# A change to a kernel

A Trainium2 kernel in raw Bass. Each change is traced through the code before it is run; then its result is given, and at the end why.

## The inputs

From the reference program:

~~~python
D_MODEL = 2048
BATCH = 1
SEQ = 1024
DEPTH = 1
CHUNK = 64
Q_BLOCK = 128
N_MIXERS = 4
BRANCH = D_MODEL
EPS = 1e-6
NEG_INF = -1e30
DIFF_V_DIM = 256
DIFF_HEADS = BRANCH // DIFF_V_DIM
DIFF_QK_DIM = DIFF_V_DIM // 2
BAND_HEAD_DIM = 64
BAND_HEADS = BRANCH // BAND_HEAD_DIM
BAND_PAST_CHUNKS = 8
BAND_PAST = BAND_PAST_CHUNKS * CHUNK
BAND_LEN = BAND_PAST + CHUNK
REL_CLIP = 256
FOX_HEAD_DIM = 128
FOX_HEADS = BRANCH // FOX_HEAD_DIM
POOL_WINDOWS = (2, 4, 8, 16)
POOL_GROUP = BRANCH // len(POOL_WINDOWS)
kernel_name = "hybrid_interleaved_streaming_encoder"
_drawn_inputs = setup_inputs
def setup_inputs(seed: int = 0) -> dict:
    key = jax.random.key(seed)
    ks = jax.random.split(key, 24)
    f32 = jnp.float32
    def nrm(k, shape, scale):
        return jax.random.normal(k, shape, f32) * scale
    D, W = D_MODEL, BRANCH
    return {
        "x": nrm(ks[0], (BATCH, SEQ, D), 1.0),
        "c": nrm(ks[1], (BATCH, D), 1.0),
        "ada_w": nrm(ks[2], (DEPTH, D, 3 * D), 0.5 * D ** -0.5),
        "ada_b": nrm(ks[3], (DEPTH, 3 * D), 0.02),
        "norm_pre": 1.0 + nrm(ks[4], (DEPTH, D), 0.05),
        "norm_post": 1.0 + nrm(ks[5], (DEPTH, D), 0.05),
        "diff_w_in": nrm(ks[6], (D, 4 * W), D ** -0.5),
        "diff_w_out": nrm(ks[7], (W, D), W ** -0.5),
        "diff_lambda_q1": nrm(ks[8], (DIFF_QK_DIM,), 0.1),
        "diff_lambda_k1": nrm(ks[9], (DIFF_QK_DIM,), 0.1),
        "diff_lambda_q2": nrm(ks[10], (DIFF_QK_DIM,), 0.1),
        "diff_lambda_k2": nrm(ks[11], (DIFF_QK_DIM,), 0.1),
        "diff_subln": 1.0 + nrm(ks[12], (DIFF_V_DIM,), 0.05),
        "band_w_in": nrm(ks[13], (D, 4 * W), D ** -0.5),
        "band_w_out": nrm(ks[14], (W, D), W ** -0.5),
        "band_rel_bias": nrm(ks[15], (BAND_HEADS, 2 * REL_CLIP + 1), 0.5),
        "fox_w_in": nrm(ks[16], (D, 4 * W + FOX_HEADS), D ** -0.5),
        "fox_w_out": nrm(ks[17], (W, D), W ** -0.5),
        "fox_forget_bias": 2.0 + nrm(ks[18], (FOX_HEADS,), 0.5),
        "pool_w_in": nrm(ks[19], (D, 2 * W), D ** -0.5),
        "pool_w_out": nrm(ks[20], (W, D), W ** -0.5),
        "pool_group_w": nrm(ks[21], (len(POOL_WINDOWS), POOL_GROUP, POOL_GROUP), POOL_GROUP ** -0.5),
        "pool_scale": 1.0 + nrm(ks[22], (W,), 0.1),
    }
def setup_inputs(seed=0):
    import zlib
    import numpy as np
    out = dict(_drawn_inputs(seed))
    spreads = {}
    factors = {'norm_pre': 3.249,
     'norm_post': 3.669,
     'diff_lambda_q1': 6.293,
     'diff_lambda_k1': 8.0,
     'diff_lambda_q2': 6.444,
     'diff_lambda_k2': 5.28,
     'diff_subln': 4.149}
    for name, (base, spread) in spreads.items():
        noise = np.random.default_rng([zlib.crc32(name.encode()), seed]).standard_normal(out[name].shape)
        drawn = base * np.exp(spread * noise) if base else spread * noise
        out[name] = __import__('jax').numpy.asarray(drawn.astype(out[name].dtype))
    for name, factor in factors.items():
        out[name] = (out[name] * factor).astype(out[name].dtype)
    return out
~~~

## The kernel

This version passes the check below. Parts that the changes do not touch are left out, as marked.

~~~python
from contextlib import ExitStack
import concourse.bass as bass
from concourse import mybir
F32 = mybir.dt.float32
F32R = mybir.dt.float32r
ALU = mybir.AluOpType
ACT = mybir.ActivationFunctionType
AX = mybir.AxisListType
P = 128
EPS = 1e-6
LAMBDA_INIT = 0.8 - 0.6
MASKED = -1e30
CHUNK = 64
def build(nc, x, c, ada_w, ada_b, norm_pre, norm_post, w_in, w_out, lq1, lk1, lq2, lk2, subln, out):
    _, SEQ, D = x.shape
    VD = subln.shape[0]
    HEADS = D // VD
    KT = D // P
    TT = SEQ // P
    HALF = SEQ // 2
    HT = HALF // P
    QKSCALE = float(lq1.shape[0]) ** -0.5
    TG = D // P
    AC = 512
# ... lines 25 to 28 left out
    KP = KT // 2
    KB = KP // 2
    PARTS_IN = 4
    GP = PARTS_IN * HEADS
    NP = 7
    NA = GP * NP
    NALL = 2 * NA
# ... lines 36 to 38 left out
    P1, P2, P6, P5, P7, P3, P4 = range(NP)
    C11, C12, C22, C21 = range(4)
    BLOCK = {P2: C11, P7: C22, P3: C12, P4: C21}
    ORDER = (C11, C22, C12, C21)
    AT = {P2: 0, P7: 1, P3: 2, P4: 3}
# ... lines 44 to 52 left out
    assert PREP0 + 4 * PREP < NA - 14
    GC = HALF
    GROUPS = D // GC
    OUTS = 2 * GROUPS * KT
    REG = OUTS - KT
    END = [(G + 1) * KT - 1 for G in range(2 * GROUPS)]
    STREAM = list(range(REG - KT)) + [u for k in range(KT) for u in (REG - KT + k, REG + k)]
    POS = {u: n for n, u in enumerate(STREAM)}
    SLOTS = [(1, 1, 1), (1, 1, 1), (1, 1, 1), (1, 1, 1), (1, 1, 2), (2, 2, 2), (2, 2, 2), (2, 2, 2)]
    assert sum(map(sum, SLOTS[:HT])) + SLOTS[HT][0] < KT - 2
# ... lines 63 to 69 stand in the diff
    assert END[EARLY] >= sum(map(sum, SLOTS)) > END[EARLY - 1]
    ctx = ExitStack()
    with ctx:
        def sem(name):
            return ctx.enter_context(nc.semaphore(name))
# ... lines 75 to 84 left out
        ident = at("ident", [P, P], F32)
        mhalf = at("mhalf", [P, TT], F32)
        ones = at("ones", [P, P], F32)
        rows = at("rows", [P, P], F32)
        cols = at("cols", [P, P], F32)
        inv_vd = at("inv_vd", [P, 1], F32)
        eps_c = at("eps_c", [P, 1], F32)
        craw = at("craw", [P, TG], F32)
        cexp = at("cexp", [P, TG], F32)
        cact = at("cact", [P, TG], F32)
        mod = at("mod", [P, 3 * KT], F32)
# ... lines 96 to 107 left out
        blk = [at(f"blk{i}", [P, 2, KB, HALF], F32R) for i in range(4)]
        x1_at = [base[0]]
        e0 = at("e0", [P, 2, KB, HALF], F32R)
        e1 = at("e1", [P, 2, KB, HALF], F32R)
# ... lines 112 to 116 left out
        raw = at("raw", [P, 2, KP, 2 * P], F32)
# ... lines 118 to 122 left out
        sums = at("sums", [P, 4, KB, P], F32)
# ... lines 124 to 126 left out
        mod_row = at("mod_row", [P, AC], F32, [cc_at[0]])
# ... lines 128 to 135 left out
        acc0 = at("acc0", [P, AC], F32, [z5_at[0] - (KB * HALF * 4) // KB])
        slotA = blk
        slotB = [e0, e1] + blk[:5]
# ... lines 139 to 143 left out
        h32 = at("h32", [P, 2, SEQ], F32, h32_at)
# ... lines 145 to 186 left out
        ps = ctx.enter_context(nc.psum_tensor("ps", [P, 8, HALF], F32))
        Y, OB, SC, VX = 2, 3, 4, 7
# ... lines 189 to 191 left out
        h_dr = dram("h_dr", [NP, P, 2, KB, HALF])
# ... lines 193 to 203 left out
        ada_used, row_ok, mod_row_ok = sem("ada_used"), sem("row_ok"), sem("mod_row_ok")
        mod_turned = sem("mod_turned")
        consts = sem("consts")
        cols_t, cols_ok = sem("cols_t"), sem("cols_ok")
        lam_p, lam_mm, lam_e, lam_ok = sem("lam_p"), sem("lam_mm"), sem("lam_e"), sem("lam_ok")
        c_e, c_ok = sem("c_e"), sem("c_ok")
        x_sq, x_ss, x_ms, x_rs, x_sc = sem("x_sq"), sem("x_ss"), sem("x_ms"), sem("x_rs"), sem("x_sc")
        acc_ok, acc_sum, mod_mm, mod_ok = sem("acc_ok"), sem("acc_sum"), sem("mod_mm"), sem("mod_ok")
        mod_sum_ok = sem("mod_sum_ok")
        xT_mm, h_ev, h_sum, h_hi = sem("xT_mm"), sem("h_ev"), sem("h_sum"), sem("h_hi")
        h_lo_p, h_lo_d = sem("h_lo_p"), sem("h_lo_d")
        stg_st = [sem("stg_st0"), sem("stg_st1")]
        blk_in = [sem(f"blk_in{i}") for i in range(NP)]
        gp_ok, gp_mm, gp_cp, gp_st = sem("gp_ok"), sem("gp_mm"), sem("gp_cp"), sem("gp_st")
        raw_in = [sem("raw_in0"), sem("raw_in1")]
        s_ok, w_hi_ok, w_ok = sem("s_ok"), sem("w_hi_ok"), sem("w_ok")
        prod, ev_a, ev_d = sem("prod"), sem("ev_a"), sem("ev_d")
# ... lines 221 to 244 left out
        R_B, R_PRE, R_POST, R_SUB, R_LAM = 0, 3 * KT, 4 * KT, 5 * KT, 5 * KT + 2
# ... lines 246 to 278 left out
        def ada_start(s):
            return ada[:, s % ADA_RING] if s % ADA_RING < 4 else ada_more[:, s % ADA_RING - 4]
# ... lines 281 to 305 left out
        def _(sp):
            def load_ada_start(s):
# ... lines 308 to 310 left out
                src = ada_v[:, 2 * r:2 * r + 2]
                for m in range(2):
                    sp.dma_start(ada_start(s)[:, :, m * 256:(m + 1) * 256],
                                 src[:, :, m * D + ch * 256:m * D + (ch + 1) * 256]).then_inc(ada0_in[s % ADA_RING], 16)
            def load_ada(s):
# ... lines 316 to 321 left out
                src = ada_v[:, 2 * r:2 * r + 2]
                if ch < 8:
                    for m in range(2):
                        sp.dma_start(ada[:, buf, :, m * 256:(m + 1) * 256],
                                     src[:, :, m * D + ch * 256:m * D + (ch + 1) * 256]).then_inc(ada_in[buf], 16)
                else:
                    g = 2 * D + (ch - 8) * AC
                    sp.dma_start(ada[:, buf], src[:, :, g:g + AC]).then_inc(ada_in[buf], 32)
            def load_raw(i):
                if i >= 2:
                    sp.wait_ge(w_ok, NP * (i - 2) + P4 + 1)
                k0, n0 = (i // GP) * KP, group_of(i) * 2 * P
                sp.dma_start(raw[:, i % 2], w_in_v[:, k0:k0 + KP, n0:n0 + 2 * P]).then_inc(raw_in[i % 2], 16)
# ... lines 335 to 339 left out
            def load_partial(i, b):
# ... lines 341 to 345 left out
                src = group_of(i), b
                sp.wait_ge(d_st[buffer_of(*src)], 16 * uses[src])
                sp.dma_start(cc[:, buf], d_dr[src[0], b]).then_inc(d_ld[buf], 16)
            def store(i, pi):
                h, part = head_part(i)
                b, o = BLOCK[pi], AT[pi]
                m, half = (0, 0, 1, 1)[b], (0, 1, 1, 0)[b]
# ... lines 353 to 358 left out
                for s, src in enumerate((ev[:, o], cc_low[:, buf])):
                    if part == 2:
                        dst = v_dr[h * SEQ + half * HALF:h * SEQ + (half + 1) * HALF].rearrange("(t p) s d -> p t s d", p=P)
                        sp.dma_start(dst[:, :, s, m * P:(m + 1) * P],
                                     src.rearrange("p (t d) -> p t d", t=HT).bitcast(F32)).then_inc(stored[o], 16)
                    else:
                        sp.dma_start((q_dr, k_dr)[part][h * 4 + m * 2 + s, :, tok], src.bitcast(F32)).then_inc(stored[o], 16)
            def load_qk(h, qb):
# ... lines 367 to 372 left out
                else:
                    sp.wait_ge(prod, NA)
# ... lines 375 to 397 left out
                a = h * NB + qb
                sp.wait_ge(oz_ok, a + 1)
                for s in range(2):
                    sp.dma_start(oz_dr[s, h * 2:h * 2 + 2, :, qb * P:(qb + 1) * P].rearrange("m p n -> p m n"),
                                 oz[:, s].bitcast(F32)).then_inc(oz_st, 16)
# ... lines 403 to 415 stand in the diff
            def load_x2(t):
                if t == 0:
                    sp.wait_ge(xT_mm, 16)
                sp.dma_start(x2[:, :, t, :], x_v[:, t, KP:KT]).then_inc(x2_in, 16)
            def store_blk(z):
                j, y = divmod(z, NP)
# ... lines 422 to 427 stand in the diff
                    load_raw(i + 2)
                if n >= 2 and (n - 2) % NP in BLOCK:
                    store_partial((n - 2) // NP, (n - 2) % NP)
                if n % 2 == 0 and n // 2 < 64:
                    load_ada(32 + n // 2)
                if n % 4 == 3 and n // 4 < TT:
                    load_x2(n // 4)
                if n == ADA0 + 16 * MODS + 8:
                    sp.wait_ge(gp_cp, 1)
                    sp.dma_start(gp_dr[:, :], gpT[0:KT, :]).then_inc(gp_st, 16)
# ... lines 438 to 443 stand in the diff
                i, pi = divmod(n, NP)
                if n < NA + 2:
                    store_partial((n - 2) // NP, (n - 2) % NP)
                if n == NA + 1:
                    load_partial(GP, C22)
                if n == NA + 2:
                    load_partial(GP, C21)
                if n == NA + 3:
                    load_partial(GP + 1, C11)
                if pi == P3 and i + 2 < 2 * GP:
                    load_raw(i + 2)
                for w in (n - 3, n - 2):
                    if w >= NA and w % NP in BLOCK and w == n - 1 - lag(w):
                        store(*divmod(w, NP))
                for w in (n - 5, n - 4):
                    if w >= NA and w % NP in BLOCK and w == n - 3 - lag(w):
# ... lines 460 to 464 left out
            def load_wo(n):
                if n < OUTS:
# ... lines 467 to 469 left out
                    else:
                        sp.wait_ge(w_ok, NALL - 1)
# ... lines 472 to 474 left out
            def load_oz(half, s, j):
                tok = slice(half * HALF, (half + 1) * HALF)
                kts = slice(j * UK, min((j + 1) * UK, KT - 2))
                sp.dma_start((hT_hi, hT_lo)[s][:, kts, tok].bitcast(F32),
                             oz_dr[s, kts, :, tok].rearrange("k p n -> p k n")).then_inc(oz_ld[half * UNITS + j], 16)
            def load_oz_first(j, s):
                if (j, s) == (UNITS - 1, 1):
                    sp.wait_ge(w_ok, NALL)
                else:
                    at_product = {(0, 1): 0, (1, 1): 1, (0, 0): 2, (1, 0): 3, (2, 0): 4, (3, 0): 5, (2, 1): 6}[j, s]
                    sp.wait_ge(prod, NALL - NP + at_product + 1)
# ... lines 486 to 515 left out
            for qb in range(NB):
                load_v(LH, qb)
                for i in range(3):
# ... lines 519 to 523 left out
                    if i == 0:
# ... lines 525 to 532 left out
                        if qb == 3:
                            sp.wait_ge(prod, NALL)
# ... lines 535 to 586 left out
        def _(pool):
            TTP = nc.gpsimd.tensor_tensor
            nc.gpsimd.memset(ones[:, :], 1.0).then_inc(consts, 1)
            nc.gpsimd.memset(ident[:, :], 0.0).then_inc(consts, 1)
            pool.wait_ge(consts, 2)
            nc.gpsimd.affine_select(out=ident[:, :], in_=ident[:, :], compare_op=ALU.not_equal, fill=1.0,
                                    base=0, pattern=[[-1, P]], channel_multiplier=1).then_inc(consts, 1)
            nc.gpsimd.memset(mhalf[:, :], -0.5).then_inc(consts, 1)
# ... lines 595 to 600 stand in the diff
                TTP(rsx[:, col], ssx[:, 0, col], ssx[:, 1, col], ALU.add).then_inc(x_ss, 1)
                pool.wait_ge(x_ss, t + 1)
# ... lines 603 to 621 stand in the diff
                src = (h32[:, 0, 0:HALF], h32[:, 1, 0:HALF], h32[:, 1, HALF:SEQ],
                       tB[:, 0], tB[:, 1], tB[:, 2], tB[:, 3])[y]
                TTP(stg[:, z % 2, 1], src, stg[:, z % 2, 0].bitcast(F32), ALU.subtract).then_inc(h_lo_p, 1)
            for n in range(NA):
                i, pi = divmod(n, NP)
                if P6 <= pi <= P3:
                    add_w(i + 1, pi - P6)
                w, g = divmod(n - ADA0 - 16, 16)
                if g == 0 and 0 <= w < MODS:
                    pool.wait_ge(acc_ok, 16 * (w + 1))
                    TTP(acc[:, w % 2, 0], acc[:, w % 2, 0], acc[:, w % 2, 1], ALU.add).then_inc(acc_sum, 1)
# ... lines 633 to 635 left out
            def slot(n):
                i, pi = divmod(n, NP)
                if n - 1 >= NA and (n - 1) % NP in BLOCK:
                    f, fp = divmod(n - 1, NP)
                    h, part = head_part(f)
                    if part == 1:
# ... lines 642 to 644 left out
                        TTP(cc_low[:, buf], cc[:, buf], ev[:, o].bitcast(F32), ALU.subtract).then_inc(post_p, 1)
                if P6 <= pi <= P3 and i + 1 < 2 * GP:
                    add_w(i + 1, pi - P6)
            def out_factor(a):
                pool.wait_ge(sq_done, a + 1)
                TTP(oms[:, :], oss[:, :], inv_vd[:, :], ALU.mult).then_inc(pl_mean, 1)
                pool.wait_ge(pl_mean, a + 1)
                TTP(oms[:, :], oms[:, :], eps_c[:, :], ALU.add).then_inc(pl_ms, 1)
                pool.wait_ge(pl_ms, a + 1)
                TTP(orr[:, :], oms[:, :], mhalf[:, 0:1], ALU.pow).then_inc(pl_rs, 1)
# ... lines 655 to 657 left out
                TTP(ofac[:, :], orr[:, :], rinv[:, 0:1], ALU.mult).then_inc(fac_ok, 1)
            for n in range(NA, NA + PARTS_IN * NP):
                slot(n)
            n = NA + PARTS_IN * NP
# ... lines 662 to 670 left out
            for n, tiles in enumerate([slice(0, HT)] + [slice(t, t + 1) for t in range(HT)]):
                pool.wait_ge(yms_ok, n + 1)
                nc.gpsimd.tensor_scalar(yrs[:, tiles], yms[:, tiles], 1.0 / D, EPS, ALU.mult, ALU.add).then_inc(yr1, 1)
                pool.wait_ge(yr1, n + 1)
                TTP(yrs[:, tiles], yrs[:, tiles], mhalf[:, tiles], ALU.pow).then_inc(yrs_ok, 1)
        @block.scalar
        def _(act):
            A = nc.scalar.activation
            act.dma_start(craw[:, :], c[0].rearrange("(p t) -> p t", t=TG)).then_inc(c_in, 16)
            for lo, hi, v in ((R_B, R_PRE, ada_b[0]), (R_PRE, R_POST, norm_pre[0]), (R_POST, R_SUB, norm_post[0]),
# ... lines 681 to 683 left out
            def high_w(m):
                i, pi = divmod(m, NP)
                a, slot_ = raw[:, i % 2], m % RING
                if pi == P1:
                    act.wait_ge(raw_in[i % 2], 16 * (i // 2 + 1))
                if pi in (P5, P6, P7, P3):
                    act.wait_ge(s_ok, 4 * i + (P5, P6, P7, P3).index(pi) + 1)
                src = {P1: a[:, 0::2, 0:P], P2: a[:, 1::2, 0:P], P6: sums[:, 1], P5: sums[:, 0], P7: sums[:, 2],
                       P3: sums[:, 3], P4: a[:, 1::2, P:2 * P]}[pi]
                if m >= RING:
                    act.wait_ge(prod, m - RING + 1)
                A(ring[:, slot_, 0], src, ACT.Copy).then_inc(w_hi_ok, 1)
            act.wait_ge(c_in, 16)
            A(cexp[:, :], craw[:, :], ACT.Exp, scale=-1.0).then_inc(c_e, 1)
            for t in range(TT):
                if t == 1:
                    act.wait_ge(lam_mm, 1)
                    A(lam[:, 0:2], ps[:, OB, P:P + 2], ACT.Exp).then_inc(lam_e, 1)
                act.wait_ge(x_in[t], 32)
                if t:
                    act.wait_ge(x_sq, 2 * t)
                A(junk[:, :].rearrange("p (k c) -> p k c", c=P), x1[:, :, t, :], ACT.Square,
                  accum_out=ssx[:, 0, t:t + 1]).then_inc(x_sq, 1)
                act.wait_ge(x_sq, 2 * t + 1)
                A(junk[:, :], x2s[:, t], ACT.Square, accum_out=ssx[:, 1, t:t + 1]).then_inc(x_sq, 1)
            act.wait_ge(x_sq, 2 * TT)
            def modulate(y):
                js, q = divmod(y, 4)
                k, half = 2 * js + q // 2, q % 2
                if q == 0:
                    act.wait_ge(mod_ok, js + 1)
                    if js:
                        act.wait_ge(h_lo_d, NP * min(js, 4))
                        act.wait_ge(h_sum, 4 * js)
                    if js > 4:
                        act.wait_ge(h_lo_p, NP * (js - 4))
# ... lines 720 to 726 stand in the diff
                b = {P1: C11, P6: C12, P5: C22, P4: C21}[pi]
                buf = buffer_of(i, b)
                act.wait_ge(prod, n + 1)
                if uses[i, b] > 1:
                    act.wait_ge(d_st[buf], 16 * (uses[i, b] - 1))
                A(cc[:, buf], ps[:, bank_of(i, pi)], ACT.Copy, scale=-1.0 if pi == P4 else 1.0).then_inc(ev_a, 1)
            for j in range(4):
                if j in (1, 2):
# ... lines 735 to 741 stand in the diff
                    else:
                        act.wait_ge(h_sum, 4 * j + y - 2)
                    src = (h32[:, 0, 0:HALF], h32[:, 1, 0:HALF], h32[:, 1, HALF:SEQ],
                           tA[:, 0], tA[:, 1], tA[:, 2], tA[:, 3])[y]
                    A(slotA[(P1, P2, P3, P5, P7, P6, P4)[y]][:, 0, j], src, ACT.Copy).then_inc(h_hi, 1)
# ... lines 747 to 756 left out
            def high_blk(z):
                j, y = divmod(z, NP)
                if y == 0:
                    act.wait_ge(h_ev, 4 * (4 + j) + 4)
                if y >= 3:
                    act.wait_ge(h_sum, 4 * (4 + j) + y - 2)
                if z >= 2:
                    act.wait_ge(stg_st[z % 2], 16 * (z // 2))
# ... lines 765 to 778 stand in the diff
                if n:
                    high_w(n + LOOK)
                j, r = divmod(n - PREP0, PREP)
                if 0 <= j < 4 and r < 4:
# ... lines 783 to 792 stand in the diff
                b, o = BLOCK[pi], AT[pi]
                if i > GP:
                    act.wait_ge(stored[o], 32 * (i - GP))
                src = cc[:, buffer_of(i, b)]
                if part == 2:
                    act.wait_ge(vt_mm, 4 * h + o + 1)
                    A(ev[:, o], ps[:, VX], ACT.Copy).then_inc(post_hi, 1)
                else:
                    act.wait_ge(*read_out(i, pi))
                    if part == 3:
                        A(evf[:, o], src, ACT.Tanh, scale=0.5).then_inc(post_hi, 1)
                    else:
                        A(ev[:, o], src, ACT.Copy, scale=QKSCALE if part == 0 else 1.0).then_inc(post_hi, 1)
            def slot_w(n):
                if n == NA:
                    first_out(NA - 1)
                if n + LOOK < NALL:
                    high_w(n + LOOK)
            def posts(n):
                for w in (n - 2, n - 1):
                    if w >= NA and w % NP in BLOCK and w == n - lag(w):
                        post_high(w)
            def exps(h, qb, m):
# ... lines 816 to 819 left out
                A(prob[:, m, 0:n], ps[:, bank:bank + 2].rearrange("p b n -> p (b n)")[:, 0:n], ACT.Exp,
                  bias=nmax[:, m:m + 1], accum_out=lsum[:, m:m + 1]).then_inc(exp_done, 1)
            def oz_high(h, qb):
# ... lines 823 to 830 left out
                A(dst, ozf[:, :, :], ACT.Copy).then_inc(oz_hi_ok, 1)
            def aT_high(h, qb):
                for half, (b, e) in enumerate(halves(qb)):
                    act.wait_ge(t_done, turned(h * NB + qb, half))
                    A(aT_hi[:, b:e], ps[:, SC + half].rearrange("p (n c) -> p n c", c=P)[:, 0:e - b],
                      ACT.Copy).then_inc(at_hi_ok, 1)
            def square(h, qb):
# ... lines 838 to 842 left out
                A(osq[:, :], ps[:, OB, 0:VD], ACT.Square, scale=rinv[:, 0:1], accum_out=oss[:, :]).then_inc(sq_done, 1)
            def before(a):
                return divmod(a - 1, NB)
            def split_next(u):
                n = u + 1
                if n < REG:
                    act.wait_ge(wo_in[POS[n] % 4], (POS[n] // 4 + 1) * 16)
                    if n < 2:
                        act.wait_ge(prod, NALL - 1)
                    else:
                        act.wait_ge(wo_used, n - 1)
                    A(w_hi[:, n % 2], w_raw[:, POS[n] % 4], ACT.Copy).then_inc(wo_hi_ok, 1)
                if REG - KT <= n < REG:
# ... lines 856 to 859 left out
                    A(wl_hi[:, m - REG].rearrange("p (a c) -> p a c", c=P), w_raw[:, POS[m] % 4],
                      ACT.Copy).then_inc(wo_hi_ok, 1)
# ... lines 862 to 886 left out
            def y_square(G, t):
# ... lines 888 to 892 left out
                A(ysq[:, :], ps[:, OUT_BANK[t]], ACT.Square, accum_out=yss[:, t, G % GROUPS:G % GROUPS + 1]).then_inc(yss_ok, 1)
# ... lines 894 to 933 left out
        def _(dve):
            V = nc.vector
            TTV, STT = V.tensor_tensor, V.scalar_tensor_tensor
            dve.wait_ge(c_e, 1)
            V.tensor_scalar(cexp[:, :], cexp[:, :], 1.0, None, ALU.add).then_inc(c_ok, 1)
# ... lines 939 to 941 left out
            TTV(cact[:, :], craw[:, :], cexp[:, :], ALU.mult).then_inc(c_ok, 1)
            dve.wait_ge(cols_t, 1)
            V.tensor_copy(cols[:, 0:R_LAM + 4], ps[:, OB, 0:R_LAM + 4]).then_inc(cols_ok, 1)
            dve.wait_ge(cols_ok, 1)
            TTV(lamp[:, 0:1], cols[:, R_LAM:R_LAM + 1], cols[:, R_LAM + 1:R_LAM + 2], ALU.mult).then_inc(lam_p, 1)
            TTV(lamp[:, 1:2], cols[:, R_LAM + 2:R_LAM + 3], cols[:, R_LAM + 3:R_LAM + 4], ALU.mult).then_inc(lam_p, 1)
            V.tensor_scalar(sub8[:, :], cols[:, R_SUB:R_SUB + 2], (1.0 - LAMBDA_INIT) / 2, None, ALU.mult).then_inc(cols_ok, 1)
            dve.wait_ge(lam_e, 1)
            TTV(lam[:, 2:3], lam[:, 1:2], lam[:, 0:1], ALU.subtract).then_inc(lam_ok, 1)
            dve.wait_ge(lam_ok, 1)
            V.tensor_scalar(lam[:, 3:4], lam[:, 2:3], -LAMBDA_INIT, None, ALU.add).then_inc(lam_ok, 1)
            def low_w(m):
                i, pi = divmod(m, NP)
                a, slot_ = raw[:, i % 2], m % RING
                src = {P1: a[:, 0::2, 0:P], P2: a[:, 1::2, 0:P], P6: sums[:, 1], P5: sums[:, 0], P7: sums[:, 2],
                       P3: sums[:, 3], P4: a[:, 1::2, P:2 * P]}[pi]
                dve.wait_ge(w_hi_ok, m + 1)
                TTV(ring[:, slot_, 1], src, ring[:, slot_, 0].bitcast(F32), ALU.subtract).then_inc(w_ok, 1)
            def block_sums(js, t, which):
                if js > 4 and which == 0:
                    dve.wait_ge(h_lo_p, NP * (js - 4))
                if which == 0:
                    dve.wait_ge(h_ev, 4 * js + 2)
                    i = TTV(t[:, 0], h32[:, 0, 0:HALF], h32[:, 0, HALF:SEQ], ALU.subtract)
                elif which == 1:
                    dve.wait_ge(h_ev, 4 * js + 4)
                    i = TTV(t[:, 1], h32[:, 1, HALF:SEQ], h32[:, 0, HALF:SEQ], ALU.subtract)
                elif which == 2:
                    dve.wait_ge(h_sum, 4 * js + 1)
                    i = STT(t[:, 2], t[:, 0], -1.0, h32[:, 1, HALF:SEQ], ALU.mult, ALU.subtract)
                else:
                    dve.wait_ge(h_sum, 4 * js + 3)
                    i = STT(t[:, 3], t[:, 2], -1.0, h32[:, 1, 0:HALF], ALU.mult, ALU.subtract)
                i.then_inc(h_sum, 1)
            for t in range(TT):
                dve.wait_ge(x_rs, t + 1)
                V.tensor_scalar(x1[:, :, t, :], x1[:, :, t, :], rsx[:, t:t + 1], None, ALU.mult).then_inc(x_sc, 1)
            def rows0(s):
                dve.wait_ge(ada0_in[s % ADA_RING], 32 * (s // ADA_RING + 1))
                for m in range(2):
                    g, src = 2 * (s % 8) + m, ada_start(s)[:, m]
                    if g == 2 * ON_DVE[0]:
                        i = V.tensor_scalar(acc0[:, :], src, cact[:, g:g + 1], None, ALU.mult)
                    else:
                        dve.wait_ge(row_ok, taken(s)[1] - 2 + m)
                        i = STT(acc0[:, :], src, cact[:, g:g + 1], acc0[:, :], ALU.mult, ALU.add)
                    i.then_inc(row_ok, 1)
            dve.wait_ge(x_sq, 2 * TT)
            for ch in range(4):
                if ch in (1, 2):
                    for m in (2 * ch - 2, 2 * ch - 1):
# ... lines 993 to 1000 stand in the diff
                    cols[:, R_PRE + k:R_PRE + k + 2], ALU.mult).then_inc(mod_ok, 1)
                def low_h(y):
                    dve.wait_ge(h_hi, NP * ch + y + 1)
                    src = (h32[:, 0, 0:HALF], h32[:, 1, 0:HALF], h32[:, 1, HALF:SEQ],
                           tA[:, 0], tA[:, 1], tA[:, 2], tA[:, 3])[y]
                    dst = slotA[(P1, P2, P3, P5, P7, P6, P4)[y]]
                    TTV(dst[:, 1, ch], src, dst[:, 0, ch].bitcast(F32), ALU.subtract).then_inc(h_lo_d, 1)
                low_h(0)
# ... lines 1009 to 1027 stand in the diff
                bank, buf = ps[:, bank_of(i, pi)], cc[:, buffer_of(i, b)]
                dve.wait_ge(prod, n + 1)
                dve.wait_ge(ev_a, 4 * i + {P2: 1, P3: 2, P7: 3}[pi])
                if pi == P7:
                    STT(buf, bank, -1.0, buf, ALU.mult, ALU.subtract).then_inc(ev_d, 1)
                else:
                    TTV(buf, bank, buf, ALU.add).then_inc(ev_d, 1)
            def ada_row(w):
                ch, g = divmod(w, 16)
                s = 32 + w // 2
                if w == 0:
                    dve.wait_ge(h_lo_d, 4 * NP)
# ... lines 1040 to 1043 left out
                dst, src = acc[:, ch % 2, g % 2], ada[:, s % 4, w % 2]
                if g < 2:
                    i = V.tensor_scalar(dst, src, cact[:, g:g + 1], None, ALU.mult)
                else:
                    dve.wait_ge(acc_ok, w - 1)
                    i = STT(dst, src, cact[:, g:g + 1], dst, ALU.mult, ALU.add)
                i.then_inc(acc_ok, 1)
            def mod_cols(w):
                dve.wait_ge(mod_mm, w + 1)
                if w < 4:
                    k = 2 * (4 + w)
                    TTV(mod[:, k:k + 2], ps[:, OB, 0:2], cols[:, R_B + k:R_B + k + 2], ALU.add).then_inc(mod_sum_ok, 1)
                    STT(mod[:, KT + k:KT + k + 2], ps[:, OB, 2:4], 1.0,
                        cols[:, R_B + KT + k:R_B + KT + k + 2], ALU.add, ALU.add).then_inc(mod_sum_ok, 1)
                    dve.wait_ge(mod_sum_ok, 2 * (4 + w) + 2)
                    TTV(mod[:, KT + k:KT + k + 2], mod[:, KT + k:KT + k + 2],
                        cols[:, R_PRE + k:R_PRE + k + 2], ALU.mult).then_inc(mod_ok, 1)
                else:
                    k = 2 * KT + 4 * (w - 4)
                    TTV(mod[:, k:k + 4], ps[:, OB, 0:4], cols[:, R_B + k:R_B + k + 4], ALU.add).then_inc(mod_ok, 1)
                    if w == MODS - 1:
                        dve.wait_ge(mod_ok, 4 + MODS)
                        TTV(mod[:, 2 * KT:3 * KT], mod[:, 2 * KT:3 * KT], cols[:, R_POST:R_POST + KT],
                            ALU.mult).then_inc(gp_ok, 1)
            for n in range(NA):
                if n and (n - 1) % NP in (P2, P7, P3):
# ... lines 1070 to 1088 left out
            def take(n):
# ... lines 1090 to 1092 left out
                dve.wait_ge(prod, n + 1)
                if pi in (P1, P6, P5, P4):
                    dve.wait_ge(d_ld[buffer_of(i, b)], 16 * loads[i, b])
                else:
                    dve.wait_ge(ev_d, 3 * GP + NP * (i - GP) + {P2: P1, P7: P5, P3: P6}[pi] + 1)
# ... lines 1098 to 1153 left out
            def oz_low(h, qb):
# ... lines 1155 to 1160 left out
                else:
                    TTV(oz[:, 1], ozf[:, :, :], oz[:, 0].bitcast(F32), ALU.subtract).then_inc(oz_ok, 1)
            def combine(h, qb):
# ... lines 1164 to 1168 left out
                STT(coef[:, :], lsum[:, 0:1], lam[:, 3:4], rinv[:, 1:2], ALU.mult, ALU.mult).then_inc(coef_ok, 1)
                dve.wait_ge(coef_ok, a + 1)
                STT(prob[:, 0, 0:n], prob[:, 1, 0:n], coef[:, 0:1], prob[:, 0, 0:n],
                    ALU.mult, ALU.add).then_inc(comb_done, 1)
            def aT_low(h, qb):
                for half, (b, e) in enumerate(halves(qb)):
                    dve.wait_ge(at_hi_ok, turned(h * NB + qb, half))
# ... lines 1176 to 1211 left out
            def y_scale(G, t):
                half, g = G // GROUPS, G % GROUPS
# ... lines 1214 to 1225 left out
            def y_rms(G, tiles):
                dve.wait_ge(yss_ok, G * HT + tiles.stop)
                V.tensor_reduce(out=yms[:, tiles], in_=yss[:, tiles, :], axis=AX.X, op=ALU.add).then_inc(yms_ok, 1)
            def finish(half, t):
                dve.wait_ge(yrs_ok, 1 + half * (t + 1))
                dve.wait_ge(y_ok, (half + 1) * GROUPS * HT - (HT - 1 - t if half else 0))
                if t == 0:
                    dve.wait_ge(xh_in, (half + 1) * HT * 16)
                if half:
                    tok = slice(t * P, (t + 1) * P)
                    for e in range(PARTS):
                        kts = slice(e * KT // PARTS, (e + 1) * KT // PARTS)
                        y, r = yx[:, kts, tok], x_late[:, kts, tok]
                        STT(r, y, yrs[:, t:t + 1], r, ALU.mult, ALU.add).then_inc(fin, 1)
                else:
                    y, r = y_sb[:, t], x_sb[:, t]
                    STT(r, y, yrs[:, t:t + 1], r, ALU.mult, ALU.add).then_inc(fin, 1)
# ... lines 1243 to 1301 left out
            for v in range(u + 2, REG):
                split_next(v)
                if v < u + 2 + HT:
                    t, n = v - u - 2, EARLY * GC // P
                    dve.wait_ge(y_ok, EARLY * HT)
                    V.tensor_copy(y_sb[:, t, 0:n * P].rearrange("p (k c) -> p k c", c=P),
                                  yx[:, 0:n, HALF + t * P:HALF + (t + 1) * P]).then_inc(y_moved, 1)
# ... lines 1309 to 1314 left out
        def _(pe):
            MM, TR = nc.tensor.matmul, nc.tensor.transpose
            pe.wait_ge(consts, 6)
            pe.wait_ge(rows_in, 8 * 16)
            TR(ps[:, OB, 0:R_LAM + 4], rows[0:R_LAM + 4, :], ident[0:R_LAM + 4, 0:R_LAM + 4]).then_inc(cols_t, 1)
            pe.wait_ge(lam_p, 2)
            MM(ps[:, OB, P:P + 2], ones[:, :], lamp[:, :], start=True, stop=True).then_inc(lam_mm, 1)
            def x_turn(y):
                js, q = divmod(y, 4)
                k, half = 2 * (js % 4) + q // 2, q % 2
# ... lines 1325 to 1360 stand in the diff
                MM(dst, a_hi, b_lo, start=False, stop=False, skip_group_check=True)
                return MM(dst, a_lo, b_hi, start=False, stop=stop, skip_group_check=True)
            def begin(j):
                for pi in EARLY_PRODUCTS:
                    if j == 0:
                        pe.wait_ge(w_ok, pi + 1)
                    pe.wait_ge(h_lo_d, NP * j + start_low(pi))
                    three(ps[:, bank_of(0, pi)], ring[:, pi, 0, j], ring[:, pi, 1, j],
# ... lines 1369 to 1385 stand in the diff
                if pi == P1 and i >= 2:
                    pe.wait_ge(*read_out(i - 2, P4))
                elif pi == P2 and i:
                    pe.wait_ge(*read_out(i - 1, P3))
                elif pi == P6:
                    pe.wait_ge(*read_out(i, P1))
                elif pi == P5:
                    pe.wait_ge(*read_out(i, P2))
                elif pi == P7:
                    pe.wait_ge(*read_out(i, P6))
                elif pi == P3:
                    pe.wait_ge(*read_out(i, P5))
                elif pi == P4:
                    pe.wait_ge(*read_out(i, P7))
                if n == NP:
                    pe.wait_ge(*read_out(0, P3))
                if i == GP:
                    pe.wait_ge(blk_in[pi], 16)
                at_ = (slotA if i < GP else slotB)[pi]
                first = pi in (P1, P2, P5)
                for j in range(KB - 1 if n in EARLY_PRODUCTS else 0, KB):
                    if i == 0:
                        pe.wait_ge(h_lo_d, NP * j + start_low(pi))
                    last = three(ps[:, bank_of(i, pi)], ring[:, n % RING, 0, j], ring[:, n % RING, 1, j],
                                 at_[:, 0, j], at_[:, 1, j], first and j == 0, j == KB - 1)
                last.then_inc(prod, 1)
            for n in range(NA):
                w, g = divmod(n - ADA0 - 16 - 2, 16)
                if g == 0 and 0 <= w < MODS:
                    pe.wait_ge(acc_sum, w + 1)
                    pe.wait_ge(mod_ok, 4 + w)
                    for b in range(4):
                        i = MM(ps[:, OB, b:b + 1], acc[:, w % 2, 0, b * P:(b + 1) * P], ones[:, 0:1], start=True, stop=True)
                    i.then_inc(mod_mm, 1)
                if n == ADA0 + 16 * MODS + 5:
                    pe.wait_ge(gp_ok, 1)
                    TR(ps[0:KT, OB, 0:P], mod[:, 2 * KT:3 * KT], ident[:, :]).then_inc(gp_mm, 1)
                j, r = divmod(n - PREP0, PREP)
                if 0 <= j < 4 and r < 4:
                    x_turn(16 + 4 * j + r)
                product(n)
            def slot(n):
                if n - 2 >= NA and (n - 2) % NP in BLOCK:
# ... lines 1429 to 1505 left out
            def tick(u):
                G, k = divmod(u, KT)
                half = G // GROUPS
                if G % GROUPS == 0 and k % UK == 0:
                    pe.wait_ge(oz_ld[half * UNITS + k // UK], 2 * 16)
                if G % GROUPS == 0 and k == KT - 2:
                    pe.wait_ge(oz7_ok, (half + 1) * HT)
# ... lines 1513 to 1571 left out
~~~

## The check

Each version is built for the chip and then run in the instruction-level simulator with its race detector on. The run must end, and the outputs must be finite and agree with the reference within bounds. A version can fail by a data race, a semaphore race, a deadlock, NaN or inf, wrong values, a read of memory that it has not written, or a refusal by the build. The simulator fills memory that was never written with NaN and refuses most reads of bytes that still belong to an earlier tile.

## Change 1, to the kernel above

~~~diff
--- before.py
+++ after.py
@@ -63,7 +63,8 @@
     PARTS = 4
     EARLY = 2
     OUT_BANK = (0, 1, 2, 7)
-    X_BANK = (3, 5, 6, 7)
+    X_BANK = (5, 6, 7)
+    ROW_BANK = (4, 3)
     EARLY_PRODUCTS = (0, 1, 3)
     ON_DVE = (1, 3, 5)
     ADA_RING = 6
@@ -403,13 +404,13 @@
             def before(a):
                 return divmod(a - 1, NB)
             for t in range(TT):
+                if t == HT:
+                    load_raw(0)
                 sp.dma_start(x1[:, :, t, :], x_v[:, t, 0:KP]).then_inc(x_in[t], 16)
                 sp.dma_start(x2s[:, t], x[0, t * P:(t + 1) * P, D // 2:D]).then_inc(x_in[t], 16)
                 load_ada_start(t)
             for s in range(8, 4 * 8):
                 load_ada_start(s)
-                if s == 11:
-                    load_raw(0)
             sp.wait_ge(*taken(28))
             sp.wait_ge(*taken(29))
             load_raw(1)
@@ -422,6 +423,14 @@
                 sp.wait_ge(h_lo_p, z + 1)
                 op = (P1, P2, P3, P5, P7, P6, P4)[y]
                 sp.dma_start(h_dr[op, :, :, j], stg[:, z % 2].bitcast(F32)).then_inc(stg_st[z % 2], 16)
+            def load_blk(op):
+                if op < 2:
+                    for e in range(2):
+                        sp.wait_ge(stg_st[e], 16 * 14)
+                    sp.wait_ge(xT_mm, 32)
+                else:
+                    sp.wait_ge(prod, NA - NP + op - 1)
+                sp.dma_start(slotB[op][:, :, :, :].bitcast(F32), h_dr[op]).then_inc(blk_in[op], 16)
             for n in range(NA):
                 i, pi = divmod(n, NP)
                 if pi == P3:
@@ -438,6 +447,10 @@
                 j, r = divmod(n - PREP0 - 5, PREP)
                 if 0 <= j < 4 and r < NP:
                     store_blk(j * NP + r)
+                if n in (NA - 22, NA - 20):
+                    load_blk((n - NA + 22) // 2)
+                if n > NA - 6:
+                    load_blk(n - NA + 7)
                 if NA - 3 <= n < NA - 1:
                     load_partial(GP, (C11, C12)[n - NA + 3])
             def slot(n):
@@ -595,6 +608,19 @@
             nc.gpsimd.memset(inv_vd[:, :], 1.0 / VD).then_inc(consts, 1)
             nc.gpsimd.memset(eps_c[:, :], EPS).then_inc(consts, 1)
             pool.wait_ge(consts, 6)
+            def add_w(i, which):
+                if which == 0:
+                    pool.wait_ge(raw_in[i % 2], 16 * (i // 2 + 1))
+                a11, a12 = raw[:, i % 2, 0::2, 0:P], raw[:, i % 2, 1::2, 0:P]
+                a21, a22 = raw[:, i % 2, 0::2, P:2 * P], raw[:, i % 2, 1::2, P:2 * P]
+                if i:
+                    pool.wait_ge(w_ok, NP * (i - 1) + (P5, P6, P7, P3)[which] + 1)
+                if i == 1 and which == 0:
+                    pool.wait_ge(h_lo_d, 3 * NP + 5)
+                if which in (1, 3):
+                    pool.wait_ge(s_ok, 4 * i + (which + 1) // 2)
+                one, two = ((a21, a22), (sums[:, 0], a11), (a11, a21), (sums[:, 1], a12))[which]
+                TTP(sums[:, which], one, two, ALU.add).then_inc(s_ok, 1)
             for t in range(TT):
                 col = slice(t, t + 1)
                 pool.wait_ge(x_sq, 2 * t + 2)
@@ -603,19 +629,8 @@
                 nc.gpsimd.tensor_scalar(rsx[:, col], rsx[:, col], 1.0 / D, EPS, ALU.mult, ALU.add).then_inc(x_ms, 1)
                 pool.wait_ge(x_ms, t + 1)
                 TTP(rsx[:, col], rsx[:, col], mhalf[:, col], ALU.pow).then_inc(x_rs, 1)
-            def add_w(i, which):
-                if which == 0:
-                    pool.wait_ge(raw_in[i % 2], 16 * (i // 2 + 1))
-                a11, a12 = raw[:, i % 2, 0::2, 0:P], raw[:, i % 2, 1::2, 0:P]
-                a21, a22 = raw[:, i % 2, 0::2, P:2 * P], raw[:, i % 2, 1::2, P:2 * P]
-                if i:
-                    pool.wait_ge(w_ok, NP * (i - 1) + (P5, P6, P7, P3)[which] + 1)
-                if which in (1, 3):
-                    pool.wait_ge(s_ok, 4 * i + (which + 1) // 2)
-                one, two = ((a21, a22), (sums[:, 0], a11), (a11, a21), (sums[:, 1], a12))[which]
-                TTP(sums[:, which], one, two, ALU.add).then_inc(s_ok, 1)
-            for which in range(4):
-                add_w(0, which)
+                if t >= HT:
+                    add_w(0, t - HT)
             def low_blk(z):
                 j, y = divmod(z, NP)
                 pool.wait_ge(h_hi, 4 * NP + z + 1)
@@ -720,7 +735,7 @@
                 if js == 4 and q == 0:
                     act.wait_ge(mod_mm, MODS)
                 act.wait_ge(xT_mm, y + 1)
-                A(h32[:, q // 2, half * HALF:(half + 1) * HALF], ps[:, X_BANK[q] if js < 4 else VX], ACT.Identity,
+                A(h32[:, q // 2, half * HALF:(half + 1) * HALF], ps[:, X_BANK[y % 3] if js < 4 else VX], ACT.Identity,
                   scale=mod[:, KT + k:KT + k + 1], bias=mod[:, k:k + 1]).then_inc(h_ev, 1)
             def first_out(n):
                 i, pi = divmod(n, NP)
@@ -735,7 +750,7 @@
                     for m in (2 * j - 2, 2 * j - 1):
                         high_w(m)
                 act.wait_ge(*taken(8 * j + 7))
-                A(mod_row[0:1, :], ps[0:1, SC], ACT.Copy).then_inc(mod_row_ok, 1)
+                A(mod_row[0:1, :], ps[0:1, ROW_BANK[j % 2]], ACT.Copy).then_inc(mod_row_ok, 1)
                 def high_h(y):
                     if y < 3:
                         act.wait_ge(h_ev, 4 * j + (1, 3, 4)[y])
@@ -765,14 +780,6 @@
                 src = (h32[:, 0, 0:HALF], h32[:, 1, 0:HALF], h32[:, 1, HALF:SEQ],
                        tB[:, 0], tB[:, 1], tB[:, 2], tB[:, 3])[y]
                 A(stg[:, z % 2, 0], src, ACT.Copy).then_inc(h_hi, 1)
-            def load_blk(op):
-                if op < 2:
-                    for e in range(2):
-                        act.wait_ge(stg_st[e], 16 * 14)
-                    act.wait_ge(xT_mm, 32)
-                else:
-                    act.wait_ge(prod, NA - NP + op - 1)
-                act.dma_start(slotB[op][:, :, :, :].bitcast(F32), h_dr[op]).then_inc(blk_in[op], 16)
             for n in range(NA):
                 if n > 1 and (n - 1) % NP in (P1, P6, P5, P4):
                     first_out(n - 1)
@@ -783,10 +790,6 @@
                     modulate(16 + 4 * j + r)
                 if 0 <= j < 4 and 4 <= r < 4 + NP:
                     high_blk(j * NP + r - 4)
-                if n in (NA - 22, NA - 20):
-                    load_blk((n - NA + 22) // 2)
-                if n > NA - 6:
-                    load_blk(n - NA + 7)
             def post_high(n):
                 i, pi = divmod(n, NP)
                 h, part = head_part(i)
@@ -993,8 +996,8 @@
                         low_w(m)
                 dve.wait_ge(mod_turned, ch + 1)
                 k = 2 * ch
-                TTV(mod[:, k:k + 2], ps[:, SC, 0:2], cols[:, R_B + k:R_B + k + 2], ALU.add).then_inc(mod_sum_ok, 1)
-                STT(mod[:, KT + k:KT + k + 2], ps[:, SC, 2:4], 1.0,
+                TTV(mod[:, k:k + 2], ps[:, ROW_BANK[ch % 2], 0:2], cols[:, R_B + k:R_B + k + 2], ALU.add).then_inc(mod_sum_ok, 1)
+                STT(mod[:, KT + k:KT + k + 2], ps[:, ROW_BANK[ch % 2], 2:4], 1.0,
                     cols[:, R_B + KT + k:R_B + KT + k + 2], ALU.add, ALU.add).then_inc(mod_sum_ok, 1)
                 dve.wait_ge(mod_sum_ok, 2 * ch + 2)
                 TTV(mod[:, KT + k:KT + k + 2], mod[:, KT + k:KT + k + 2],
@@ -1009,19 +1012,19 @@
                 block_sums(ch, tA, 0)
                 low_h(1)
                 block_sums(ch, tA, 1)
+                low_h(3)
                 if ch < 3:
                     rows0(8 * ch + 8 + ON_DVE[0])
-                low_h(3)
                 block_sums(ch, tA, 2)
                 low_h(2)
+                if ch < 3:
+                    rows0(8 * ch + 8 + ON_DVE[1])
                 low_h(4)
                 block_sums(ch, tA, 3)
                 if ch < 3:
-                    rows0(8 * ch + 8 + ON_DVE[1])
+                    rows0(8 * ch + 8 + ON_DVE[2])
                 low_h(5)
                 low_h(6)
-                if ch < 3:
-                    rows0(8 * ch + 8 + ON_DVE[2])
             def first_out(n):
                 i, pi = divmod(n, NP)
                 b = BLOCK[pi]
@@ -1325,36 +1328,36 @@
                 if js < 4:
                     if y == 0:
                         pe.wait_ge(x_sc, TT)
-                    if y == 0:
-                        pe.wait_ge(cols_ok, 1)
-                        pe.wait_ge(lam_e, 1)
-                    if js:
-                        pe.wait_ge(h_ev, y - 3)
+                    if y >= 3:
+                        pe.wait_ge(h_ev, y - 2)
                 else:
                     if y == 16:
                         pe.wait_ge(x_sc, 2 * TT)
                     pe.wait_ge(h_ev, y)
                 src = x1 if js < 4 else x2
                 for t in range(HT):
-                    i = TR(ps[:, X_BANK[q] if js < 4 else VX, t * P:(t + 1) * P], src[:, k, half * HT + t], ident[:, :])
+                    i = TR(ps[:, X_BANK[y % 3] if js < 4 else VX, t * P:(t + 1) * P], src[:, k, half * HT + t], ident[:, :])
                 i.then_inc(xT_mm, 1)
             def ada_rows(s):
                 ch, r = divmod(s, 8)
                 if s == 0:
                     pe.wait_ge(c_ok, 3)
                 pe.wait_ge(ada0_in[s % ADA_RING], 32 * (s // ADA_RING + 1))
-                if r == 0 and ch:
-                    pe.wait_ge(mod_ok, ch)
+                if s == 8:
+                    pe.wait_ge(cols_ok, 1)
+                    pe.wait_ge(lam_e, 1)
+                if r == 0 and ch >= 2:
+                    pe.wait_ge(mod_ok, ch - 1)
                 for g in (2 * r, 2 * r + 1):
-                    i = MM(ps[0:1, SC], cact[:, g:g + 1], ada_start(s)[:, g % 2], start=g == 0, stop=g == TG - 1)
+                    i = MM(ps[0:1, ROW_BANK[ch % 2]], cact[:, g:g + 1], ada_start(s)[:, g % 2], start=g == 0, stop=g == TG - 1)
                 i.then_inc(ada_used, 1)
             def ada_sum(ch):
                 pe.wait_ge(row_ok, 2 * len(ON_DVE) * ch)
-                MM(ps[0:1, SC], ones[:, 0:1], acc0[:, :], start=False, stop=False)
+                MM(ps[0:1, ROW_BANK[ch % 2]], ones[:, 0:1], acc0[:, :], start=False, stop=False)
             def mod_turn(ch):
                 pe.wait_ge(mod_row_ok, ch + 1)
                 for b in range(4):
-                    i = MM(ps[:, SC, b:b + 1], mod_row[0:1, b * P:(b + 1) * P], ones[0:1, 0:1], start=True, stop=True)
+                    i = MM(ps[:, ROW_BANK[ch % 2], b:b + 1], mod_row[0:1, b * P:(b + 1) * P], ones[0:1, 0:1], start=True, stop=True)
                 i.then_inc(mod_turned, 1)
             def three(dst, a_hi, a_lo, b_hi, b_lo, start, stop):
                 MM(dst, a_hi, b_hi, start=start, stop=False, skip_group_check=True)
@@ -1369,17 +1372,18 @@
                           slotA[pi][:, 0, j], slotA[pi][:, 1, j], j == 0, False)
             for ch in range(4):
                 for r in range(8):
+                    if r == 6 and ch:
+                        begin(ch - 1)
                     if r == 7 and ch:
                         ada_sum(ch)
                     if not on_dve(8 * ch + r):
                         ada_rows(8 * ch + r)
-                    if r == (4 if ch else 7):
-                        for q in range(4):
-                            x_turn(4 * ch + q)
+                    if r == 1 and ch:
+                        x_turn(4 * ch - 1)
+                for q in range(3):
+                    x_turn(4 * ch + q)
                 mod_turn(ch)
-                if ch >= 2:
-                    begin(ch - 2)
-            begin(2)
+            x_turn(15)
             def product(n):
                 i, pi = divmod(n, NP)
                 pe.wait_ge(w_ok, n + 1)
~~~

### Trace

1. Hunks in order.
- Constants: `X_BANK` becomes (5, 6, 7), and new `ROW_BANK = (4, 3)`, where 4 is SC and 3 is OB.
- SP start: `load_raw(0)` moves to t == HT.
- SP: `load_blk` arrives from ACT, called at n = NA-22, NA-20 and n > NA-6. It touches slotB, `h_dr`, `stg_st`, `blk_in`, `xT_mm`, `prod`.
- Pool: `add_w` is defined earlier, with a new wait for i == 1; `add_w(0, t - HT)` runs inside the t loop (`sums`, `s_ok`).
- ACT: `modulate` reads `X_BANK[y % 3]`; `mod_row` is read from `ROW_BANK[j % 2]`; `load_blk` is removed.
- DVE: `mod` is read from `ROW_BANK[ch % 2]`; `rows0` and `low_h` are reordered.
- PE: `x_turn` bank and waits, `ada_rows` bank and waits, `ada_sum`, `mod_turn`, and a new schedule: `begin(ch - 1)` at r == 6, `x_turn(4 * ch - 1)` at r == 1, three turns after each r loop, `x_turn(15)` at the end.

2. X banks. `x_turn(y)` writes `X_BANK[y % 3]` and waits `h_ev, y - 2` for y >= 3. y = 3: bank 5, last read by `modulate(0)`, whose increment makes `h_ev` 1; the wait is for 1. y = 7: bank 6, last used by y = 4, wait 5, which `modulate(4)` provides. y = 15: bank 5, used by y = 12, wait 13. ACT evaluates in y order, so each wait names the right reader. y = 16 uses VX = 7 and waits `h_ev, 16`, past y = 14, which held bank 7. Closed by `pe.wait_ge(h_ev, y - 2)`.

3. Row banks. Does chunk 1 in bank 3 overwrite the transposed `cols` or the lambda product? The first write of bank 3 by the rows is s = 8 (r = 0, not in `ON_DVE`). `if s == 8` waits `cols_ok, 1` (the DVE copy out of OB) and `lam_e, 1` (the ACT Exp of OB). Both readers are done. s = 16 returns to bank 4 with `mod_ok, 1`, and s = 24 returns to bank 3 with `mod_ok, 2`. `mod_ok` is incremented after `dve.wait_ge(mod_sum_ok, 2 * ch + 2)`, so both PSUM reads of that chunk have finished. `mod_turn` follows `mod_row_ok`, which is ACT's read of the same bank. The first matmul has `start=g == 0`, so the has_written bits are cleared, as the Trainium skill's PSUM page requires of the first matmul of a group. Nothing wrong there.

4. `x_turn(3)` at ch = 1, r = 1. It needs `h_ev` >= 1, hence `modulate(0)`, hence `mod_ok` >= 1, hence `mod_turned` >= 1. `mod_turn(0)` was issued at the end of ch = 0, ahead of it. The wait can be met.

5. `begin` at ch = 1, r = 6. The call is `begin(0)`, which runs
`for pi in EARLY_PRODUCTS:` with (0, 1, 3), and for j == 0 `pe.wait_ge(w_ok, pi + 1)`.
The waits are therefore `w_ok` >= 1, then 2, then 4. Which instruction makes `w_ok` 4? The increments come only from `low_w`: `TTV(ring[:, slot_, 1], ...).then_inc(w_ok, 1)`. On DVE they are issued in
`if ch in (1, 2): for m in (2 * ch - 2, 2 * ch - 1): low_w(m)`.
ch = 1 gives m = 0, 1 and `w_ok` reaches 2. ch = 2 gives m = 2, 3 and `w_ok` reaches 4. So the third wait needs DVE to reach ch = 2.

6. Can DVE reach ch = 2 while PE sits in `begin(0)`? After low_w(0), low_w(1) in ch = 1, DVE meets `dve.wait_ge(mod_turned, ch + 1)`, which is `mod_turned` >= 2. That increment comes from `mod_turn(1)`, which PE issues after the r loop of ch = 1, behind r = 6 in the same queue. PE is at r = 6 and waits for `w_ok` 4. The loop is closed: PE waits for DVE's ch = 2, and DVE waits for PE's end of ch = 1.

7. Does another path supply `w_ok` 4? `low_w(2)` itself waits `w_hi_ok, 3`, from ACT's `high_w(2)`, issued at j = 2. ACT at j = 1 issues high_w(0), high_w(1), then `act.wait_ge(*taken(8 * j + 7))`, that is taken(15). r = 7 is not on DVE, so row 15 is a PE `ada_rows` at ch = 1, r = 7, also behind r = 6. ACT is stuck as well. The later `low_w` calls of the main loop come after the ch loop on DVE, so they cannot help. Pool's earlier `add_w(0, ...)` only raises `s_ok`.

8. Is the old order free of this? There `begin(ch - 2)` followed `mod_turn(ch)` from ch = 2, so the first `w_ok, 4` was met after `mod_turn(2)`; DVE issues low_w(2) and low_w(3) at the top of ch = 2, once `mod_turn(1)` has freed it from ch = 1. The new placement moves the wait ahead of `mod_turn(1)`, but the DVE and ACT splits (two weights at chunk 1, two at chunk 2) are not touched by the diff.

9. Does anything stop PE earlier? The `w_ok` 1 and 2 waits can be met at DVE ch = 1: high_w(0) needs `raw_in[0]`, now loaded at t == HT. `h_lo_d` at j = 0 needs `start_low(pi)`, at most 7 from its use; DVE's ch = 0 pass supplies 7, with `rows0(9)`, `rows0(11)` and `rows0(13)` among its steps. The `row_ok` and `ada0_in` conditions for those depend partly on left-out `taken`. Either way PE cannot pass r = 6.

10. Remaining places, briefly. Pool's `add_w(0, 1)` waits `s_ok, 1`, from `add_w(0, 0)`, and `add_w(0, 3)` waits 2: fine. `add_w(1, 0)` waits `h_lo_d` 26, under the 28 that the four chunks give. The memory that `raw` and `sums` share with other buffers is in left-out lines, so the earlier load and sums cannot be judged. SP's `load_blk(0)` at n = NA-22 needs all 28 `store_blk` calls already issued; `PREP0` and `PREP` are left out, so this stays open. It lies after the stop found above.

11. Weighing. Banks, row handoffs and X-bank waits hold. The cycle of steps 5 to 7 depends on program order and counts alone, so it holds on every schedule: PE at `pe.wait_ge(w_ok, 4)`, DVE at `mod_turned` 2, ACT at taken(15). A race from the unseen aliasing is only possible and is not shown. The forecast is that the run never ends.

Verdict before the run: it deadlocks (chance of passing: 3 in 100).

### Result

The version deadlocked.

~~~text
DeadlockException: Deadlock detected!
simulate(): machine quiescent with 18 timeline(s) still parked — deadlock:
  core 0 I-12548: parked on SemWait { wait: SyncWait { sync_type: semaphore, id: 167, ant_name: Some("w_ok"), wait_mode: sem_ge_imm, wait_value: Some(4), wait_reg: None }, receive_overhead_ns: 12 }
  core 0 I-205: parked on SemWait { wait: SyncWait { sync_type: semaphore, id: 121, ant_name: Some("ada_used"), wait_mode: sem_ge_imm, wait_value: Some(12), wait_reg: None }, receive_overhead_ns: 0 }
  core 0 I-2720: parked on SemWait { wait: SyncWait { sync_type: semaphore, id: 164, ant_name: Some("raw_in1"), wait_mode: sem_ge_imm, wait_value: Some(16), wait_reg: None }, receive_overhead_ns: 8 }
  core 0 I-4227: parked on SemWait { wait: SyncWait { sync_type: semaphore, id: 121, ant_name: Some("ada_used"), wait_mode: sem_ge_imm, wait_value: Some(13), wait_reg: None }, receive_overhead_ns: 8 }
  core 0 I-7828: parked on SemWait { wait: SyncWait { sync_type: semaphore, id: 124, ant_name: Some("mod_turned"), wait_mode: sem_ge_imm, wait_value: Some(2), wait_reg: None }, receive_overhead_ns: 7 }
[cut]
~~~

## Trying a fix

Steps 5 to 7 found it: `w_ok` 4 is PE's wait in `begin(0)`, `mod_turned` 2 is DVE's, `ada_used` 13 ACT's `taken(15)`. Weights 2 and 3 must be split at chunk 1, keeping the early `begin`; their sums are now ready by then.

~~~diff
--- before.py
+++ after.py
@@ -747,6 +747,6 @@
                 A(cc[:, buf], ps[:, bank_of(i, pi)], ACT.Copy, scale=-1.0 if pi == P4 else 1.0).then_inc(ev_a, 1)
             for j in range(4):
-                if j in (1, 2):
-                    for m in (2 * j - 2, 2 * j - 1):
+                if j == 1:
+                    for m in range(4):
                         high_w(m)
                 act.wait_ge(*taken(8 * j + 7))
@@ -992,6 +992,6 @@
             dve.wait_ge(x_sq, 2 * TT)
             for ch in range(4):
-                if ch in (1, 2):
-                    for m in (2 * ch - 2, 2 * ch - 1):
+                if ch == 1:
+                    for m in range(4):
                         low_w(m)
                 dve.wait_ge(mod_turned, ch + 1)
~~~

All four splits now precede ACT's `taken(15)` and DVE's `mod_turned` 2, so `w_ok` 4 needs nothing behind `begin(0)` on PE. `high_w(2)` and `high_w(3)` need only `s_ok` 2 and 1, raised during the x loop. Ring slots 2 and 3 fill one chunk earlier; the chunk buffers still live at chunk 2 likely lie elsewhere. The moved `load_blk`, with `PREP` unseen, and aliasing of the earlier `raw` and `sums` remain the main risks. Chance of passing: 77 in 100.

The patched version passed the check.

The pass confirms the cause and cures the fault: both halves of weights 2 and 3 come ahead of the chunk 1 waits, with the early `begin` kept. The patched version was not run on a chip. It gives up spreading the splits over chunks 1 and 2. `begin(ch - 2)` at r == 6 from ch = 2, with `begin(2)` after the loop, would also break the cycle, but gives up the earlier start. The aliasing and `taken` remarks rested on left-out lines.

## Why change 1 failed

The code's own counts and queue order decide the case: an engine must not wait for a count whose increment lies, on another engine, behind a wait that a later instruction of the first one answers. Before the change `begin(ch - 2)` came after `mod_turn(2)`, which protected these lines. A chip would hang as well: the Trainium skill's hang page lists unsatisfiable semaphore waits as a cause (not run).

The trace in hindsight. The forecast before the run was right, and steps 5 and 6 decided it. Step 7 leaned on the left-out `taken`; the printed `ada_used` 13 fits its row 15, if chunk 0 runs all 8 rows on PE. Its remark on later `low_w` calls rested on left-out lines of the main loop. Step 9's doubt about an earlier stop is settled, since PE did reach the `w_ok` 4 wait. Step 10's doubts on the aliasing of `raw` and `sums` and on `PREP0` were left open by the deadlocked run; the patched version passed the check with those lines unchanged, so no fault showed there.

To carry over. When a block of waits is moved earlier on one engine, list for each semaphore the counts it now awaits and find where the other engines issue those increments; if a wait in front of such an increment needs an instruction that the moved engine issues after its own wait, the queues lock.
